# A change to a kernel

A Trainium2 kernel in Tile. Each change is traced through the code before it is run; then its result is given, and at the end why.

## The inputs

From the reference program:

~~~python
D_MODEL = 1024
BATCH = 1
SEQ = 512
DEPTH = 1
ATTN_HEADS = 8
ATTN_HEAD_DIM = 64
ATTN_WIDTH = ATTN_HEADS * ATTN_HEAD_DIM
KV_LATENT = 128
IDX_HEADS = 8
IDX_HEAD_DIM = 64
TOPK_MAX = 256
Q_BLOCK = 128
POOL_WINDOWS = (2, 4, 8, 16)
POOL_GROUP = 128
POOL_WIDTH = len(POOL_WINDOWS) * POOL_GROUP
N_EXPERTS = 32
TOP_K_EXPERTS = 4
D_FF = 1024
SWIGLU_LIMIT = 7.0
SWIGLU_ALPHA = 1.702
MOE_BLOCK = 128
DEEPNORM_ALPHA = (2.0 * DEPTH) ** 0.25
DEEPNORM_BETA = (8.0 * DEPTH) ** -0.25
LN_EPS = 1e-5
N_MOD = 6
IN_SIZES = (ATTN_WIDTH, KV_LATENT, IDX_HEADS * IDX_HEAD_DIM, IDX_HEAD_DIM, IDX_HEADS, POOL_WIDTH, 2 * D_MODEL)
IN_COLS = sum(IN_SIZES)
kernel_name = 'hybrid_dsa_pool_moe_deepnorm_block'
_drawn_inputs = setup_inputs
def setup_inputs(seed: int = 0) -> dict:
    key = jax.random.key(seed)
    ks = jax.random.split(key, 24)
    f32 = jnp.float32
    L, D, E, F, R = DEPTH, D_MODEL, N_EXPERTS, D_FF, KV_LATENT
    nrm = lambda k, shape, s: jax.random.normal(k, shape, f32) * s
    return {
        'x': nrm(ks[0], (BATCH, SEQ, D), 1.0),
        'c': nrm(ks[1], (BATCH, D), 1.0),
        'w_ada': nrm(ks[2], (L, D, N_MOD * D), 0.5 * D ** -0.5),
        'b_ada': nrm(ks[3], (L, N_MOD * D), 0.01),
        'w_in': nrm(ks[4], (L, D, IN_COLS), D ** -0.5),
        'kv_norm_g': 1.0 + nrm(ks[5], (L, R), 0.02),
        'w_uk': nrm(ks[6], (L, R, ATTN_HEADS, ATTN_HEAD_DIM), R ** -0.5),
        'w_uv': nrm(ks[7], (L, R, ATTN_HEADS, ATTN_HEAD_DIM), R ** -0.5),
        'w_pool_group': nrm(ks[8], (L, len(POOL_WINDOWS), POOL_GROUP, POOL_GROUP), POOL_GROUP ** -0.5),
        'pool_scale': 1.0 + nrm(ks[9], (L, POOL_WIDTH), 0.02),
        'w_branch_attn': nrm(ks[10], (L, ATTN_WIDTH, D), ATTN_WIDTH ** -0.5),
        'w_branch_pool': nrm(ks[11], (L, POOL_WIDTH, D), POOL_WIDTH ** -0.5),
        'w_out': nrm(ks[12], (L, D, D), D ** -0.5 * DEEPNORM_BETA),
        'ln1_g': 1.0 + nrm(ks[13], (L, D), 0.02),
        'ln1_b': nrm(ks[14], (L, D), 0.02),
        'w_router': nrm(ks[15], (L, D, E), D ** -0.5),
        'b_router': nrm(ks[16], (L, E), 0.01),
        'w_gate_up': nrm(ks[17], (L, E, D, 2 * F), D ** -0.5),
        'b_gate_up': nrm(ks[18], (L, E, 2 * F), 0.01),
        'w_down': nrm(ks[19], (L, E, F, D), F ** -0.5 * DEEPNORM_BETA),
        'b_down': nrm(ks[20], (L, E, D), 0.01),
        'ln2_g': 1.0 + nrm(ks[21], (L, D), 0.02),
        'ln2_b': nrm(ks[22], (L, D), 0.02),
    }
def setup_inputs(seed=0):
    import zlib
    import numpy as np
    out = dict(_drawn_inputs(seed))
    spreads = {}
    factors = {'b_ada': 5.966,
     'kv_norm_g': 34.57,
     'pool_scale': 119.619,
     'b_router': 22.889,
     'b_gate_up': 55.741,
     'b_down': 39.512,
     'ln2_g': 21.023,
     'ln2_b': 21.408}
    for name, (base, spread) in spreads.items():
        noise = np.random.default_rng([zlib.crc32(name.encode()), seed]).standard_normal(out[name].shape)
        drawn = base * np.exp(spread * noise) if base else spread * noise
        out[name] = __import__('jax').numpy.asarray(drawn.astype(out[name].dtype))
    for name, factor in factors.items():
        out[name] = (out[name] * factor).astype(out[name].dtype)
    return out
~~~

## The kernel

This version passes the check below.

~~~python
from contextlib import ExitStack
import concourse.bass as bass
import concourse.tile as tile
from concourse import mybir
from concourse.masks import make_identity
from concourse._compat import with_exitstack
import concourse._compat as _compat
def _quiet(msg, *args, **kwargs):
    pass
_compat.warn_once_per_call_stack = _quiet
_compat.log.warn_once_per_call_stack = _quiet
bass.log.warn_once_per_call_stack = _quiet
F32 = mybir.dt.float32
FR = mybir.dt.float32r
BF = mybir.dt.bfloat16
I32 = mybir.dt.int32
AF = mybir.ActivationFunctionType
OP = mybir.AluOpType
AX = mybir.AxisListType
P = 128
S = 512
D = 1024
KD = D // P
NT = S // P
H = 8
HD = 64
R = 128
E = 32
FF = 1024
TOPK = 128
Q0, CK0, QI0, KI0, WI0, U0, G0 = 0, 512, 640, 1152, 1216, 1224, 1736
ALPHA = 2.0 ** 0.25
EPS = 1e-5
NEG = -3.0e38
TAKEN = -3.3e38
BIG = 1.0e30
LIMIT = 7.0
SWI = 1.702
@with_exitstack
def tile_hybrid_block(ctx, tc, x, c, w_ada, b_ada, w_in, kv_norm_g, w_uk, w_uv, w_pool_group,
                      pool_scale, w_branch_attn, w_branch_pool, w_out, ln1_g, ln1_b, w_router,
                      b_router, w_gate_up, b_gate_up, w_down, b_down, ln2_g, ln2_b, out, dbg=None):
    nc = tc.nc
    dbg = dbg or {}
    x2, out2 = x[0], out[0]
    w_ada, b_ada, w_in = w_ada[0], b_ada[0], w_in[0]
    w_gate_up, b_gate_up, w_down, b_down = w_gate_up[0], b_gate_up[0], w_down[0], b_down[0]
    psum = ctx.enter_context(tc.tile_pool(name="psum", bufs=1, space=bass.MemoryType.PSUM))
    consts = ctx.enter_context(tc.tile_pool(name="consts", bufs=1))
    stream = ctx.enter_context(tc.tile_pool(name="stream", bufs=1))
    dram = ctx.enter_context(tc.tile_pool(name="dram", bufs=1, space=bass.MemoryType.DRAM))
    keep = ctx.enter_context(tc.tile_pool(name="keep", bufs=1))
    RAW, WSP = 4, 2
    def bank(tag, shape=None, dt=F32):
        bufs = {"a": 4, "b": 2, "c": 2}[tag]
        return psum.tile(shape or [P, 512], dt, name="ps_" + tag, tag=tag, bufs=bufs)
    def raw_tile(shape):
        return stream.tile(shape, F32, name="raw", tag="raw", bufs=RAW)
    def split(src, shape):
        pair = ft.tile([P, 2] + shape[1:], FR, name="w_pair", tag="w_pair", bufs=WSP)
        hi, lo = pair[:, 0], pair[:, 1]
        nc.scalar.activation(hi, src, AF.Copy)
        nc.vector.tensor_sub(lo, src, hi.bitcast(F32))
        return hi, lo
    def dump(name, ap, view=None):
        if name in dbg:
            nc.sync.dma_start(dbg[name] if view is None else view(dbg[name]), ap)
    ident = consts.tile([P, P], F32, name="ident")
    make_identity(nc, ident)
    ones = consts.tile([P, P], F32, name="ones")
    nc.vector.memset(ones, 1.0)
    front = ExitStack()
    ft = front.enter_context(tc.tile_pool(name="front", bufs=1))
    def slot(shape, tag, dt=F32, bufs=1, name=None):
        return ft.tile(shape, dt, name=name or tag, tag=tag, bufs=bufs)
    cp = slot([12, P], "cp")
    nc.sync.dma_start(cp[0:8], c.rearrange("b (k p) -> (b k) p", p=P))
    nc.sync.dma_start(cp[8:12], pool_scale.rearrange("b (k p) -> (b k) p", p=P))
    bada = slot([12, 512], "bada")
    nc.sync.dma_start(bada, b_ada.rearrange("(n q) -> n q", q=512))
    x_t = []
    for t in range(NT):
        xt = keep.tile([P, D], F32, name=f"x_{t}", tag=f"x_{t}")
        nc.sync.dma_start(xt, x2[t * P:(t + 1) * P, :])
        x_t.append(xt)
    def load_ada(n, k):
        w = raw_tile([P, 2048])
        nc.sync.dma_start(w, w_ada[k * P:(k + 1) * P, n * 2048:(n + 1) * 2048])
        return w
    ada0 = [load_ada(0, k) for k in range(4)]
    dist = consts.tile([P, S], F32, name="dist")
    nc.gpsimd.iota(dist, pattern=[[1, S]], base=-(S - P), channel_multiplier=-1,
                   allow_small_or_imprecise_dtypes=True)
    negm = slot([P, P], "negm")
    nc.vector.tensor_scalar(negm, dist[:, S - P:], 0.0, NEG, op0=OP.is_gt, op1=OP.mult)
    inv_n = slot([P, 16], "inv_n")
    nc.gpsimd.iota(inv_n, pattern=[[1, 16]], base=1, channel_multiplier=0,
                   allow_small_or_imprecise_dtypes=True)
    cpT_ps = bank("c")
    nc.tensor.transpose(cpT_ps[:, 0:12], cp, ident[0:12, 0:12])
    cpT = consts.tile([P, 12], F32, name="cpT")
    nc.scalar.copy(cpT, cpT_ps[:, 0:12])
    sig_c = slot([P, 8], "sig_c")
    nc.scalar.activation(sig_c, cpT[:, 0:8], AF.Sigmoid)
    cond = slot([P, 8, 32], "cond")
    nc.vector.memset(cond, 0.0)
    nc.vector.tensor_mul(cond[:, :, 0], cpT[:, 0:8], sig_c)
    def ada_mm(n, tiles_of):
        ps = [bank("a") for _ in range(4)]
        for g in range(2):
            tiles = tiles_of(g)
            for b in range(4):
                for j in range(4):
                    nc.tensor.matmul(ps[b][32 * j:32 * j + 32, :], cond[:, 4 * g + j, :],
                                     tiles[j][:, b * 512:(b + 1) * 512], start=(g == 0), stop=(g == 1))
        part = slot([P, 4, 512], "C3", name="part")
        for b in range(4):
            t = part[:, b, :]
            if b % 2:
                nc.scalar.copy(t, ps[b])
            else:
                nc.vector.tensor_copy(t, ps[b])
        return part
    part = ada_mm(0, lambda g: ada0 if g == 0 else [load_ada(0, 4 + j) for j in range(4)])
    mod_ps = bank("c")
    for j in range(16):
        o = mod_ps[:, j:j + 1]
        cols = slice((j % 4) * P, (j % 4 + 1) * P)
        nc.tensor.matmul(o, part[:, j // 4, cols], ones[:, 0:1], start=True, stop=False)
        nc.tensor.matmul(o, bada[:, cols], ident[0:12, j // 4:j // 4 + 1], start=False, stop=True)
    mod1 = consts.tile([P, 16], F32, name="mod1")
    nc.vector.tensor_copy(mod1[:, 0:8], mod_ps[:, 0:8])
    nc.vector.tensor_scalar(mod1[:, 8:16], mod_ps[:, 8:16], 1.0, None, op0=OP.add)
    h_hi = [slot([P, 4, S], f"A{i}", FR, name="h_hi") for i in range(2)]
    h_lo = [slot([P, 4, S], f"A{i + 2}", FR, name="h_lo") for i in range(2)]
    xT = [slot([P, 4, S], f"B{i}", name="xT") for i in range(2)]
    for k in range(KD):
        ps = bank("c")
        for t in range(NT):
            nc.tensor.transpose(ps[:, t * P:(t + 1) * P], x_t[t][:, k * P:(k + 1) * P], ident)
        nc.scalar.copy(xT[k // 4][:, k % 4, :], ps)
    for k in range(KD):
        o, i = k // 4, k % 4
        v = xT[o][:, i, :]
        nc.vector.tensor_scalar(v, v, mod1[:, 8 + k:9 + k], mod1[:, k:k + 1], op0=OP.mult, op1=OP.add)
        nc.scalar.activation(h_hi[o][:, i, :], v, AF.Copy)
        nc.vector.tensor_sub(h_lo[o][:, i, :], v, h_hi[o][:, i, :].bitcast(F32))
    def hh(k):
        return h_hi[k // 4][:, k % 4, :]
    def hl(k):
        return h_lo[k // 4][:, k % 4, :]
    w_in_v = w_in.rearrange("(k p) n -> p k n", p=P)
    def proj(wh, wl):
        ps = bank("a")
        for k in range(KD):
            nc.tensor.matmul(ps, wh[:, k, :], hh(k), start=(k == 0), stop=False)
            nc.tensor.matmul(ps, wh[:, k, :], hl(k), start=False, stop=False)
            nc.tensor.matmul(ps, wl[:, k, :], hh(k), start=False, stop=(k == KD - 1))
        return ps
    def load_cols(col, width):
        w = raw_tile([P, KD, width])
        nc.sync.dma_start(w, w_in_v[:, :, col:col + width])
        return w
    kib = raw_tile([P, KD, 2 * HD])
    nc.sync.dma_start(kib[:, :, 0:HD], w_in_v[:, :, KI0:KI0 + HD])
    nc.sync.dma_start(kib[:, :, HD:], w_in_v[:, :, KI0:KI0 + HD])
    wh, wl = split(kib, [P, KD, P])
    ps = proj(wh, wl)
    kiT = slot([P, S], "kiT")
    nc.scalar.copy(kiT, ps)
    qiT = slot([P, 4, S], "C1", name="qiT")
    for g in range(2):
        w = load_cols(QI0 + g * 256, 256)
        for j in range(2):
            wh, wl = split(w[:, :, j * P:(j + 1) * P], [P, KD, P])
            ps = proj(wh, wl)
            nc.scalar.mul(qiT[:, 2 * g + j, :], ps, HD ** -0.5)
    ckw = raw_tile([P, KD, R])
    nc.sync.dma_start(ckw, w_in_v[:, :, CK0:CK0 + R])
    wiw = slot([P, KD, H], "wiw")
    nc.sync.dma_start(wiw, w_in_v[:, :, WI0:WI0 + H])
    kvg = slot([P, R], "kvg")
    nc.sync.dma_start(kvg, kv_norm_g.to_broadcast([P, R]))
    wh, wl = split(ckw, [P, KD, R])
    wi2 = slot([P, 2, KD, H], "wi2", FR)
    nc.scalar.activation(wi2[:, 0], wiw, AF.Copy)
    nc.vector.tensor_sub(wi2[:, 1], wiw, wi2[:, 0].bitcast(F32))
    wi = slot([P, NT, H], "wi")
    ckv = slot([P, NT, R], "ckv")
    ssum = slot([P, NT], "ssum")
    sq = slot([P, R], "sq")
    for t in range(NT):
        ts = slice(t * P, (t + 1) * P)
        ps, pw = bank("b"), bank("c")
        for k in range(KD):
            for o, vh, vl in ((ps[:, 0:R], wh, wl), (pw[:, 0:H], wi2[:, 0], wi2[:, 1])):
                nc.tensor.matmul(o, hh(k)[:, ts], vh[:, k, :], start=(k == 0), stop=False)
                nc.tensor.matmul(o, hh(k)[:, ts], vl[:, k, :], start=False, stop=False)
                nc.tensor.matmul(o, hl(k)[:, ts], vh[:, k, :], start=False, stop=(k == KD - 1))
        nc.vector.tensor_scalar(wi[:, t, :], pw[:, 0:H], H ** -0.5, None, op0=OP.mult)
        nc.scalar.activation(sq, ps[:, 0:R], AF.Square, accum_out=ssum[:, t:t + 1])
        nc.vector.tensor_copy(ckv[:, t, :], ps[:, 0:R])
    rms = slot([P, NT], "rms")
    nc.vector.tensor_scalar(rms, ssum, 1.0 / R, EPS, op0=OP.mult, op1=OP.add)
    nc.scalar.activation(rms, rms, AF.Sqrt)
    nc.vector.reciprocal(rms, rms)
    ckvT = slot([P, S], "ckvT")
    ps = bank("c")
    for t in range(NT):
        nc.vector.scalar_tensor_tensor(ckv[:, t, :], ckv[:, t, :], rms[:, t:t + 1], kvg,
                                       op0=OP.mult, op1=OP.mult)
        nc.tensor.transpose(ps[:, t * P:(t + 1) * P], ckv[:, t, :], ident)
    nc.scalar.copy(ckvT, ps)
    dsel = []
    for b in range(NT):
        n = (b + 1) * P
        d0 = dist[:, S - n:]
        dm = slot([P, n], f"dsel{b}", name="dsel")
        dsel.append(dm)
        if b == 0:
            nc.vector.tensor_scalar(dm, d0, 0.0, -BIG, op0=OP.is_gt, op1=OP.mult)
            nc.vector.tensor_add(dm, dm, d0)
            continue
        for h in range(H):
            hp = slice((h % 2) * HD, (h % 2 + 1) * HD)
            ps = bank("b")
            nc.tensor.matmul(ps[:, 0:n], qiT[hp, h // 2, b * P:(b + 1) * P], kiT[hp, 0:n],
                             start=True, stop=True)
            r = slot([P, S], "relu", bufs=2)
            nc.scalar.activation(r[:, 0:n], ps[:, 0:n], AF.Relu)
            if h == 0:
                nc.vector.tensor_scalar(dm, r[:, 0:n], wi[:, b, h:h + 1], None, op0=OP.mult)
            else:
                nc.vector.scalar_tensor_tensor(dm, r[:, 0:n], wi[:, b, h:h + 1], dm,
                                               op0=OP.mult, op1=OP.add)
        nc.vector.tensor_add(dm[:, n - P:n], dm[:, n - P:n], negm)
        for _ in range(TOPK // 8):
            m8 = slot([P, 8], "m8", bufs=2)
            nc.vector.max(m8, dm)
            nc.vector.match_replace(dm, m8, dm, TAKEN)
        nc.vector.tensor_scalar(dm, dm, TAKEN, BIG, op0=OP.is_equal, op1=OP.mult)
        nc.vector.scalar_tensor_tensor(dm, dm, -BIG, d0, op0=OP.add, op1=OP.add)
    mod_rows = dram.tile([4, D], F32, name="mod_rows")
    for n in range(1, 3):
        part = ada_mm(n, lambda g: [load_ada(n, 4 * g + j) for j in range(4)])
        for b in range(4):
            ps = bank("b")
            nc.tensor.matmul(ps[0:1, :], ones[:, 0:1], part[:, b, :], start=True, stop=False)
            nc.tensor.matmul(ps[0:1, :], ident[0:12, 4 * n + b:4 * n + b + 1], bada, start=False, stop=True)
            row = slot([1, 512], "relu", bufs=2, name="row")
            nc.scalar.copy(row, ps[0:1, :])
            i = 4 * (n - 1) + b
            nc.gpsimd.dma_start(mod_rows[i // 2:i // 2 + 1, (i % 2) * 512:(i % 2 + 1) * 512], row)
    qT = slot([P, 4, S], "C0", name="qT")
    for g in range(2):
        w = load_cols(Q0 + g * 256, 256)
        for j in range(2):
            wh, wl = split(w[:, :, j * P:(j + 1) * P], [P, KD, P])
            ps = proj(wh, wl)
            nc.scalar.copy(qT[:, 2 * g + j, :], ps)
    wpg = slot([P, 4, P], "wpg")
    nc.sync.dma_start(wpg, w_pool_group[0].rearrange("g c d -> c g d"))
    yp_hi = slot([P, 4, S], "C3", FR, name="yp_hi")
    yp_lo = slot([P, 4, S], "D1", FR, name="yp_lo")
    PAD = 16
    for g in range(4):
        if g % 2 == 0:
            w = load_cols(U0 + g * P, 256)
        wh, wl = split(w[:, :, (g % 2) * P:(g % 2 + 1) * P], [P, KD, P])
        ps = proj(wh, wl)
        win = 2 << g
        u = slot([P, PAD + S], "u", bufs=2)
        nc.gpsimd.memset(u[:, 0:PAD], 0.0)
        nc.scalar.copy(u[:, PAD:], ps)
        cur = u
        step = 1
        while step < win:
            nxt = slot([P, PAD + S], "usum", bufs=2)
            if 2 * step < win:
                nc.gpsimd.memset(nxt[:, 0:PAD], 0.0)
            nc.gpsimd.tensor_add(nxt[:, PAD:], cur[:, PAD:], cur[:, PAD - step:PAD + S - step])
            cur = nxt
            step *= 2
        pooled = slot([P, S], "relu", bufs=2, name="pooled")
        nc.vector.scalar_tensor_tensor(pooled, cur[:, PAD:], 1.0 / win, u[:, PAD:],
                                       op0=OP.mult, op1=OP.subtract)
        cnt = slot([P, 16], "cnt")
        nc.vector.tensor_scalar(cnt, inv_n, float(win), None, op0=OP.min)
        nc.vector.reciprocal(cnt, cnt)
        nc.vector.tensor_mul(cnt, cnt, cur[:, PAD:PAD + 16])
        nc.vector.tensor_sub(pooled[:, 0:16], cnt, u[:, PAD:PAD + 16])
        ps = bank("b")
        nc.tensor.matmul(ps, wpg[:, g, :], pooled, start=True, stop=True)
        sc = cpT[:, 8 + g:9 + g]
        nc.scalar.activation(yp_hi[:, g, :], ps, AF.Copy, scale=sc)
        nc.vector.scalar_tensor_tensor(yp_lo[:, g, :], ps, sc, yp_hi[:, g, :].bitcast(F32),
                                       op0=OP.mult, op1=OP.subtract)
    sig = [slot([P, 4, S], f"B{i}", name="sig") for i in range(4)]
    def gate_tile(n):
        return sig[n // 4][:, n % 4, :]
    def branch(wh, wl, vh, vl):
        ps = bank("a")
        for k in range(4):
            nc.tensor.matmul(ps, wh[:, k, :], vh[:, k, :], start=(k == 0), stop=False)
            nc.tensor.matmul(ps, wh[:, k, :], vl[:, k, :], start=False, stop=False)
            nc.tensor.matmul(ps, wl[:, k, :], vh[:, k, :], start=False, stop=(k == 3))
        return ps
    wba = w_branch_attn[0].rearrange("(k p) n -> p k n", p=P)
    wbp = w_branch_pool[0].rearrange("(k p) n -> p k n", p=P)
    for g in (4, 5, 6, 7, 0, 1, 2, 3):
        w = load_cols(G0 + g * 256, 256)
        if g >= 4 and g % 2 == 0:
            wb = raw_tile([P, 4, 512])
            nc.sync.dma_start(wb, wbp[:, :, (g - 4) * 256:(g - 2) * 256])
        for j in range(2):
            wh, wl = split(w[:, :, j * P:(j + 1) * P], [P, KD, P])
            ps = proj(wh, wl)
            n = 2 * g + j
            nc.scalar.activation(gate_tile(n), ps, AF.Sigmoid)
            if g >= 4 and j == 1:
                cs = (g % 2) * 256
                wh, wl = split(wb[:, :, cs:cs + 256], [P, 4, 256])
                for i in range(2):
                    ps = branch(wh[:, :, i * P:(i + 1) * P], wl[:, :, i * P:(i + 1) * P], yp_hi, yp_lo)
                    v = gate_tile(2 * g + i)
                    nc.vector.tensor_mul(v, ps, v)
    wuk = slot([P, 512], "relu", bufs=2, name="wuk")
    nc.sync.dma_start(wuk, w_uk[0].rearrange("r h d -> r (h d)"))
    wuv = slot([P, 512], "wpg", name="wuv")
    nc.sync.dma_start(wuv, w_uv[0].rearrange("r h d -> r (h d)"))
    ps = bank("c")
    for j in range(4):
        nc.tensor.transpose(ps[:, j * P:(j + 1) * P], wuk[:, j * P:(j + 1) * P], ident)
    wukT = slot([P, 4, P], "bada", name="wukT")
    nc.scalar.copy(wukT, ps.rearrange("p (j r) -> p j r", j=4))
    ya_hi = slot([P, 4, S], "C1", FR, name="ya_hi")
    ya_lo = slot([P, 4, S], "D1", FR, name="ya_lo")
    for b in range(NT):
        n = (b + 1) * P
        qs = slice(b * P, (b + 1) * P)
        ql = [slot([P, 4, P], "u", bufs=2, name="ql") for _ in range(2)]
        pse, pso = bank("b"), bank("b")
        for j in range(4):
            nc.tensor.matmul(pse[:, j * P:(j + 1) * P], wukT[0:HD, j, :], qT[0:HD, j, qs],
                             start=True, stop=True)
            nc.tensor.matmul(pso[:, j * P:(j + 1) * P], wukT[HD:, j, :], qT[HD:, j, qs],
                             start=True, stop=True)
        nc.scalar.mul(ql[0].rearrange("p j t -> p (j t)"), pse, HD ** -0.5)
        nc.scalar.mul(ql[1].rearrange("p j t -> p (j t)"), pso, HD ** -0.5)
        ya_ps = bank("c")
        for g in range(2):
            lg = slot([P, 4, S], f"A{g}", name="lg")
            mx = slot([P, 4], "mx", bufs=2)
            sm = slot([P, 4], "sm", bufs=2)
            for i in range(4):
                h = 4 * g + i
                ps = bank("a")
                nc.tensor.matmul(ps[:, 0:n], ql[h % 2][:, h // 2, :], ckvT[:, 0:n], start=True, stop=True)
                nc.vector.scalar_tensor_tensor(lg[:, i, 0:n], dsel[b], 2.0 ** -(h + 1), ps[:, 0:n],
                                               op0=OP.mult, op1=OP.add)
            nc.vector.tensor_reduce(mx, lg[:, :, 0:n], axis=AX.X, op=OP.max, negate=True)
            for i in range(4):
                nc.scalar.activation(lg[:, i, 0:n], lg[:, i, 0:n], AF.Exp, bias=mx[:, i:i + 1],
                                     accum_out=sm[:, i:i + 1])
            nc.vector.reciprocal(sm, sm)
            for i in range(4):
                nc.vector.tensor_scalar(lg[:, i, 0:n], lg[:, i, 0:n], sm[:, i:i + 1], None, op0=OP.mult)
            o_ps = bank("b")
            for s in range(b + 1):
                pt = bank("a")
                for i in range(4):
                    nc.tensor.transpose(pt[:, i * P:(i + 1) * P], lg[:, i, s * P:(s + 1) * P], ident)
                pT = slot([P, 512], "usum", bufs=2, name="pT")
                if s % 2:
                    nc.vector.tensor_copy(pT, pt)
                else:
                    nc.scalar.copy(pT, pt)
                nc.tensor.matmul(o_ps, ckv[:, s, :], pT, start=(s == 0), stop=(s == b))
            oT = slot([P, 512], "relu", bufs=2, name="oT")
            nc.scalar.copy(oT, o_ps)
            for i in range(4):
                h = 4 * g + i
                nc.tensor.matmul(ya_ps[(h % 2) * HD:(h % 2 + 1) * HD, (h // 2) * P:(h // 2 + 1) * P],
                                 wuv[:, h * HD:(h + 1) * HD], oT[:, i * P:(i + 1) * P],
                                 start=True, stop=True)
        ya_v = ya_ps.rearrange("p (j t) -> p j t", j=4)
        nc.scalar.activation(ya_hi[:, :, qs], ya_v, AF.Copy)
        nc.vector.tensor_sub(ya_lo[:, :, qs], ya_v, ya_hi[:, :, qs].bitcast(F32))
    m_hi = [slot([P, 4, S], f"A{i}", FR, name="m_hi") for i in range(2)]
    m_lo = [slot([P, 4, S], f"A{i + 2}", FR, name="m_lo") for i in range(2)]
    for n in range(KD):
        if n % 4 == 0:
            w = raw_tile([P, 4, 512])
            nc.sync.dma_start(w, wba[:, :, n * P:(n + 4) * P])
        if n % 2 == 0:
            wh, wl = split(w[:, :, (n % 4) * P:(n % 4 + 2) * P], [P, 4, 256])
        cs = slice((n % 2) * P, (n % 2 + 1) * P)
        ps = branch(wh[:, :, cs], wl[:, :, cs], ya_hi, ya_lo)
        m = slot([P, S], "relu", bufs=2, name="m")
        nc.vector.tensor_mul(m, ps, gate_tile(n))
        nc.vector.tensor_add(m, m, gate_tile(KD + n))
        mh, ml = m_hi[n // 4][:, n % 4, :], m_lo[n // 4][:, n % 4, :]
        nc.scalar.activation(mh, m, AF.Copy)
        nc.vector.tensor_sub(ml, m, mh.bitcast(F32))
    def brow(dst, src):
        nc.gpsimd.dma_start(dst, src.to_broadcast([P, D]))
    rows0 = slot([P, 2, D], "C0", name="rows0")
    rows1 = slot([P, 2, D], "C3", name="rows1")
    rows2 = slot([P, 2, D], "B0", name="rows2")
    gate1, sh2, sc2, g1, b1 = rows0[:, 0], rows0[:, 1], rows2[:, 0], rows1[:, 0], rows1[:, 1]
    brow(gate1, mod_rows[0:1, :])
    brow(g1, ln1_g)
    brow(b1, ln1_b)
    brow(sh2, mod_rows[1:2, :])
    brow(sc2, mod_rows[2:3, :])
    nc.vector.tensor_scalar(sc2, sc2, 1.0, None, op0=OP.add)
    xr = x_t
    wo = w_out[0].rearrange("(k p) n -> p k n", p=P)
    for g in range(4):
        w = raw_tile([P, KD, 256])
        nc.sync.dma_start(w, wo[:, :, g * 256:(g + 1) * 256])
        parts = [split(w[:, 4 * i:4 * i + 4, :], [P, 4, 256]) for i in range(2)]
        cs = slice(g * 256, (g + 1) * 256)
        for t in range(NT):
            ts = slice(t * P, (t + 1) * P)
            ps = bank("a")
            o = ps[:, 0:256]
            for k in range(KD):
                wh, wl = parts[k // 4]
                a_hi, a_lo = m_hi[k // 4][:, k % 4, ts], m_lo[k // 4][:, k % 4, ts]
                nc.tensor.matmul(o, a_hi, wh[:, k % 4, :], start=(k == 0), stop=False)
                nc.tensor.matmul(o, a_hi, wl[:, k % 4, :], start=False, stop=False)
                nc.tensor.matmul(o, a_lo, wh[:, k % 4, :], start=False, stop=(k == KD - 1))
            r = slot([P, 256], "relu", bufs=2, name="r")
            nc.vector.tensor_mul(r, o, gate1[:, cs])
            nc.vector.scalar_tensor_tensor(xr[t][:, cs], xr[t][:, cs], ALPHA, r, op0=OP.mult, op1=OP.add)
    eps = consts.tile([P, 1], F32, name="eps")
    nc.vector.memset(eps, EPS)
    wrt = slot([P, KD, E], "wrt")
    nc.sync.dma_start(wrt, w_router[0].rearrange("(k p) e -> p k e", p=P))
    brt = slot([P, E], "brt")
    nc.sync.dma_start(brt, b_router.to_broadcast([P, E]))
    h2_rows = dram.tile([S, D], F32, name="h2_rows")
    rl = keep.tile([P, NT, E], F32, name="rl")
    def normalized(pool, v, n):
        st = pool.tile([P, 2, 6], F32, name="ln_st", tag="ln_st", bufs=2)
        mv = pool.tile([P, 2], F32, name="ln_mv", tag="ln_mv", bufs=2)
        rs = pool.tile([P, 2], F32, name="ln_rs", tag="ln_rs", bufs=2)
        for i in range(2):
            nc.vector.bn_stats(st[:, i, :], v[:, i * 512:(i + 1) * 512])
        nc.vector.bn_aggr(mv, st)
        nc.scalar.activation(rs[:, 0:1], mv[:, 1:2], AF.Sqrt, bias=eps)
        nc.vector.reciprocal(rs[:, 0:1], rs[:, 0:1])
        nc.vector.scalar_tensor_tensor(rs[:, 1:2], mv[:, 0:1], -1.0, rs[:, 0:1], op0=OP.mult, op1=OP.mult)
        nc.scalar.activation(n, v, AF.Identity, scale=rs[:, 0:1], bias=rs[:, 1:2])
    for t in range(NT):
        v = xr[t]
        dump("r1", v, lambda a: a[t * P:(t + 1) * P, :])
        n = slot([P, D], "B1", name="ln_n")
        normalized(ft, v, n)
        nc.vector.tensor_mul(n, n, g1)
        nc.vector.tensor_add(v, n, b1)
        h2 = slot([P, D], ("B2", "B3")[t % 2], name="h2")
        nc.vector.tensor_mul(h2, v, sc2)
        nc.vector.tensor_add(h2, h2, sh2)
        nc.sync.dma_start(h2_rows[t * P:(t + 1) * P, :], h2)
        dump("h2", h2, lambda a: a[t * P:(t + 1) * P, :])
        hT = slot([P, KD, P], "D1", name="h2T")
        for i in range(2):
            ps = bank("c")
            for k in range(4):
                nc.tensor.transpose(ps[:, k * P:(k + 1) * P], h2[:, (4 * i + k) * P:(4 * i + k + 1) * P], ident)
            nc.scalar.copy(hT[:, 4 * i:4 * i + 4, :].rearrange("p k t -> p (k t)"), ps)
        ps = bank("b", [P, E])
        for k in range(KD):
            nc.tensor.matmul(ps, hT[:, k, :], wrt[:, k, :], start=(k == 0), stop=(k == KD - 1))
        nc.vector.tensor_add(rl[:, t, :], ps, brt)
    mask = keep.tile([P, NT, E], F32, name="mask")
    gate = keep.tile([P, NT, E], F32, name="gate")
    top = keep.tile([P, NT, 8], F32, name="top")
    pick = keep.tile([P, NT, 8], F32, name="pick")
    ntop = keep.tile([P, NT], F32, name="ntop")
    gsum = keep.tile([P, NT], F32, name="gsum")
    nc.vector.memset(pick, -NEG)
    for t in range(NT):
        nc.vector.max(top[:, t, :], rl[:, t, :])
        nc.vector.tensor_copy(pick[:, t, 0:4], top[:, t, 0:4])
        nc.vector.match_replace(mask[:, t, :], pick[:, t, :], rl[:, t, :], TAKEN)
        nc.vector.tensor_scalar(ntop[:, t:t + 1], top[:, t, 0:1], -1.0, None, op0=OP.mult)
        nc.scalar.activation(gate[:, t, :], rl[:, t, :], AF.Exp, bias=ntop[:, t:t + 1])
    nc.vector.tensor_scalar(mask, mask, TAKEN, None, op0=OP.is_equal)
    for t in range(NT):
        nc.vector.scalar_tensor_tensor(gate[:, t, :], gate[:, t, :], 1.0, mask[:, t, :], op0=OP.mult,
                                       op1=OP.mult, accum_out=gsum[:, t:t + 1])
    nc.vector.reciprocal(gsum, gsum)
    for t in range(NT):
        nc.vector.tensor_scalar(gate[:, t, :], gate[:, t, :], gsum[:, t:t + 1], None, op0=OP.mult)
    dump("G", gate, lambda a: a.rearrange("(t p) e -> p t e", p=P))
    before = keep.tile([P, P], BF, name="before")
    nc.vector.tensor_scalar(before, dist[:, S - P:], 0.0, None, op0=OP.is_gt)
    ones_b = keep.tile([P, P], BF, name="ones_b")
    nc.vector.memset(ones_b, 1.0)
    mask_b = keep.tile([P, NT, E], BF, name="mask_b")
    nc.vector.tensor_copy(mask_b, mask)
    pos_ps = bank("c", [P, NT, E])
    for t in range(NT):
        nc.tensor.matmul(pos_ps[:, t, :], before, mask_b[:, t, :], start=True, stop=(t == 0))
        for u in range(t):
            nc.tensor.matmul(pos_ps[:, t, :], ones_b, mask_b[:, u, :], start=False, stop=(u == t - 1))
    pos1 = keep.tile([P, NT, E], F32, name="pos1")
    nc.vector.scalar_tensor_tensor(pos1, pos_ps, 1.0, mask, op0=OP.add, op1=OP.mult)
    cnt_ps = bank("c", [P, E])
    for t in range(NT):
        nc.tensor.matmul(cnt_ps, ones_b, mask_b[:, t, :], start=(t == 0), stop=(t == NT - 1))
    count = keep.tile([P, E], F32, name="count")
    nc.scalar.copy(count, cnt_ps)
    tok = keep.tile([P, NT, 2], F32, name="tok")
    nc.gpsimd.iota(tok[:, :, 0], pattern=[[1, NT]], base=0, channel_multiplier=0,
                   allow_small_or_imprecise_dtypes=True)
    nc.gpsimd.iota(tok[:, :, 1], pattern=[[0, NT]], base=0, channel_multiplier=1,
                   allow_small_or_imprecise_dtypes=True)
    slots = keep.tile([P, P], BF, name="slots")
    nc.vector.tensor_scalar(slots, dist[:, S - P:], tok[:, 0, 1:2], 1.0, op0=OP.add, op1=OP.add)
    spare = keep.tile([P, 1], F32, name="spare")
    nc.vector.tensor_scalar(spare, tok[:, 0, 1:2], float(S), None, op0=OP.add)
    AUXN = 6
    def fill_aux(aux, g, n):
        gf = keep.tile([P, NT, n], F32, name=f"gf{n}")
        for t in range(NT):
            nc.vector.memset(aux[:, t, :, 0], float(t))
        nc.vector.tensor_copy(aux[:, :, :, 1], tok[:, :, 1:2].to_broadcast([P, NT, n]))
        nc.vector.tensor_copy(aux[:, :, :, 2], g)
        nc.vector.tensor_sub(gf, g, aux[:, :, :, 2])
        nc.vector.tensor_copy(aux[:, :, :, 3], gf)
        nc.vector.tensor_sub(gf, gf, aux[:, :, :, 3])
        nc.vector.tensor_copy(aux[:, :, :, 4], gf)
        nc.vector.memset(aux[:, :, :, 5], 1.0)
    aux = keep.tile([P, NT, E, AUXN], BF, name="aux")
    fill_aux(aux, gate, E)
    front.close()
    mp = ctx.enter_context(tc.tile_pool(name="moe", bufs=1))
    def mt(shape, tag, dt=F32, bufs=1, name=None):
        return mp.tile(shape, dt, name=name or tag, tag=tag, bufs=bufs)
    acc_rows = dram.tile([S + P, D], F32, name="acc_rows")
    zero = mt([P, D], "y", bufs=2, name="zero")
    nc.vector.memset(zero, 0.0)
    for t in range(NT + 1):
        nc.sync.dma_start(acc_rows[t * P:(t + 1) * P, :], zero)
    bias = []
    for name, src, n in (("bias_gu", b_gate_up, 2 * FF), ("bias_dn", b_down, D)):
        v = mt([2 * E, n], "xT", bufs=2, name="bias_v")
        nc.sync.dma_start(v[0:E], src)
        nc.sync.dma_start(v[E:], src)
        hl2 = mt([2 * E, n], name, FR)
        tmp = mt([2 * E, n], "aT", bufs=2, name="bias_t")
        nc.scalar.activation(hl2, v, AF.Copy)
        nc.vector.tensor_sub(tmp, v, hl2.bitcast(F32))
        nc.vector.tensor_copy(hl2[E:], tmp[E:])
        bias.append(hl2)
    bias_gu, bias_dn = bias
    pick_e = keep.tile([2 * E, E], FR, name="pick_e")
    nc.vector.tensor_add(pick_e, ident[0:2 * E, 0:E], ident[0:2 * E, E:2 * E])
    def slots_of(cols, aux_of, n):
        ps = bank("c", [P, n, AUXN])
        for i in range(n):
            oh = mt([P, NT, P], "oh", BF, bufs=2)
            for t in range(NT):
                nc.vector.tensor_scalar(oh[:, t, :], slots, cols(i)[:, t:t + 1], None, op0=OP.is_equal)
            for t in range(NT):
                nc.tensor.matmul(ps[:, i, :], oh[:, t, :], aux_of(i, t), start=(t == 0), stop=(t == NT - 1))
        v = mt([P, n, AUXN], f"sl_v{n}", bufs=2)
        nc.vector.tensor_copy(v, ps)
        rd = mt([P, n], f"sl_rd{n}", I32, bufs=2)
        nc.vector.scalar_tensor_tensor(rd, v[:, :, 0], float(P), v[:, :, 1], op0=OP.mult, op1=OP.add)
        gt = mt([P, n], f"sl_g{n}", bufs=2)
        nc.vector.tensor_add(gt, v[:, :, 2], v[:, :, 3])
        nc.vector.tensor_add(gt, gt, v[:, :, 4])
        un = mt([P, n], f"sl_u{n}", bufs=2)
        nc.vector.tensor_scalar(un, v[:, :, 5], -1.0, 1.0, op0=OP.mult, op1=OP.add)
        nc.vector.tensor_scalar(un, un, spare, None, op0=OP.mult)
        wr = mt([P, n], f"sl_wr{n}", I32, bufs=2)
        nc.vector.tensor_add(wr, un, rd)
        return rd, wr, gt
    def tokens(rd):
        xg = mt([P, D], "xg")
        nc.gpsimd.indirect_dma_start(out=xg, out_offset=None, in_=h2_rows[:, :],
                                     in_offset=bass.IndirectOffsetOnAxis(ap=rd, axis=0))
        return xg
    def half_T(src, pair, i):
        ps = bank("c", [P, 4, P])
        for k in range(4):
            nc.tensor.transpose(ps[:, k, :], src[:, k * P:(k + 1) * P], ident)
        ks = slice(4 * i, 4 * i + 4)
        nc.scalar.activation(pair[:, 0, ks, :], ps, AF.Copy)
        nc.vector.tensor_sub(pair[:, 1, ks, :], ps, pair[:, 0, ks, :].bitcast(F32))
    def split_T(src, tag):
        pair = mt([P, 2, KD, P], tag, FR, bufs=2)
        for i in range(2):
            half_T(src[:, i * 512:(i + 1) * 512], pair, i)
        return pair
    RAW2 = 3
    def raw2(i):
        if i % (RAW + RAW2) < RAW:
            return raw_tile([P, 2048])
        return mt([P, 2048], "raw2", bufs=RAW2)
    AHEAD = 2
    class Stream:
        def __init__(self, sources):
            self.sources, self.ready, self.n = list(sources), [], 0
        def fetch(self):
            if self.n == len(self.sources):
                return
            w = raw2(self.n)
            src, a = self.sources[self.n]
            nc.sync.dma_start(w.rearrange("p (a n) -> p a n", a=a) if a > 1 else w, src)
            hi = mt([P, 2048], "w_hi", FR, bufs=AHEAD + 1)
            lo = mt([P, 2048], "w_lo", FR, bufs=AHEAD + 1)
            nc.scalar.activation(hi, w, AF.Copy)
            nc.vector.tensor_sub(lo, w, hi.bitcast(F32))
            self.ready.append((hi, lo))
            self.n += 1
        def next(self):
            while len(self.ready) < AHEAD + 1 and self.n < len(self.sources):
                self.fetch()
            return self.ready.pop(0)
    def three(ps, a, k, w, n, last):
        hi, lo = w
        for j in range(4 // n):
            for part, m in ((1, hi), (0, hi), (0, lo)):
                for i in range(n):
                    cs = slice((j * n + i) * 512, (j * n + i + 1) * 512)
                    nc.tensor.matmul(ps[i], a[:, part, k + j, :], m[:, cs], start=False,
                                     stop=last and part == 0 and m is lo and j == 4 // n - 1)
    def gate_up(xT, ws, sel, between=None):
        ps = [bank("a") for _ in range(4)]
        for i in range(4):
            nc.tensor.matmul(ps[i], sel, bias_gu[:, i * 512:(i + 1) * 512], start=True, stop=False)
        for k in range(KD):
            three(ps, xT, k, ws.next(), 4, k == KD - 1)
            for f in (between or {}).get(k, ()):
                f()
        return ps
    one = mt([P, 1], "one")
    nc.vector.memset(one, 1.0)
    def swiglu(ps):
        pair = mt([P, 2, KD, P], "aT", FR, bufs=2)
        act = []
        for i in range(2):
            g, l, s = (mt([P, 512], n, bufs=2) for n in ("sw_g", "sw_l", "sw_s"))
            nc.vector.tensor_scalar(g, ps[i], LIMIT, None, op0=OP.min)
            nc.scalar.activation(l, ps[2 + i], AF.Identity, bias=one)
            nc.gpsimd.tensor_scalar(l, l, LIMIT + 1.0, 1.0 - LIMIT, op0=OP.min, op1=OP.max)
            nc.scalar.activation(s, g, AF.Sigmoid, scale=SWI)
            nc.gpsimd.tensor_mul(l, l, g)
            nc.gpsimd.tensor_mul(l, l, s)
            act.append(l)
        return pair, act
    def down(aT, ws, sel, gt, wr):
        ps = [bank("b") for _ in range(2)]
        for i in range(2):
            nc.tensor.matmul(ps[i], sel, bias_dn[:, i * 512:(i + 1) * 512], start=True, stop=False)
        for q in range(KD // 2):
            three(ps, aT, 2 * q, ws.next(), 2, q == KD // 2 - 1)
        y = mt([P, D], "y", bufs=2)
        for i in range(2):
            nc.scalar.activation(y[:, i * 512:(i + 1) * 512], ps[i], AF.Copy, scale=gt)
        nc.gpsimd.indirect_dma_start(out=acc_rows[:, :], out_offset=bass.IndirectOffsetOnAxis(ap=wr, axis=0),
                                     in_=y, in_offset=None, compute_op=OP.add)
    def gu_src(e):
        return [(w_gate_up[e, k * P:(k + 1) * P, :], 1) for k in range(KD)]
    def dn_src(e):
        return [(w_down[e, q * 2 * P:(q + 1) * 2 * P, :].rearrange("(a p) n -> p a n", p=P), 2)
                for q in range(KD // 2)]
    NB = 4
    lists = {}
    def batch(b):
        lists[b] = slots_of(lambda i: pos1[:, :, b * NB + i], lambda i, t: aux[:, t, b * NB + i, :], NB)
    def of(e):
        rd, wr, gt = lists[e // NB]
        i = e % NB
        return rd[:, i:i + 1], wr[:, i:i + 1], gt[:, i:i + 1]
    def halves(srcs, pair):
        return [lambda i=i: half_T(srcs[i], pair, i) for i in range(2)]
    def next_tokens(e):
        xg = tokens(of(e)[0])
        pair = mt([P, 2, KD, P], "xT", FR, bufs=2)
        return pair, halves([xg[:, i * 512:(i + 1) * 512] for i in range(2)], pair)
    batch(0)
    xT, steps = next_tokens(0)
    for f in steps:
        f()
    pend, steps_a = None, []
    order = gu_src(0)
    for e in range(1, E):
        order += gu_src(e) + dn_src(e - 1)
    ws = Stream(order + dn_src(E - 1))
    for e in range(E):
        sel = pick_e[:, e:e + 1].to_broadcast([2 * E, P])
        between = {2: steps_a[:1], 3: steps_a[1:]}
        if e % NB == 0 and e + NB < E:
            between[4] = [lambda e=e: batch(e // NB + 1)]
        if e + 1 < E:
            xT_next, steps = next_tokens(e + 1)
            between.update({5: steps[:1], 6: steps[1:]})
        ps = gate_up(xT, ws, sel, between)
        aT, act = swiglu(ps)
        steps_a = halves(act, aT)
        if pend:
            down(*pend)
        _, wr, gt = of(e)
        pend = (aT, ws, sel, gt, wr)
        xT = xT_next
    for f in steps_a:
        f()
    down(*pend)
    more = keep.tile([P, 3, E], F32, name="more")
    nc.vector.tensor_scalar(more[:, 0], count, float(P), None, op0=OP.is_gt)
    for i in (2, 3):
        nc.vector.scalar_tensor_tensor(more[:, 0], count, float(i * P), more[:, 0], op0=OP.is_gt, op1=OP.add)
    cur, step = 0, 1
    nc.vector.tensor_copy(more[:, 1], more[:, 0])
    src = 1
    while step < E:
        dst = 3 - src
        nc.vector.tensor_copy(more[:, dst, 0:step], more[:, src, 0:step])
        nc.vector.tensor_add(more[:, dst, step:], more[:, src, step:], more[:, src, 0:E - step])
        src, step = dst, step * 2
    cum = more[:, src]
    total = keep.tile([P, 1], I32, name="total")
    nc.vector.tensor_copy(total, cum[:, E - 1:E])
    exps = keep.tile([P, E], F32, name="exps")
    nc.gpsimd.iota(exps, pattern=[[1, E]], base=0, channel_multiplier=0, allow_small_or_imprecise_dtypes=True)
    row32 = keep.tile([P, 1], F32, name="row32")
    nc.vector.tensor_scalar(row32, tok[:, 0, 1:2], float(E), -float(E), op0=OP.is_ge, op1=OP.mult)
    nc.vector.tensor_add(row32, row32, tok[:, 0, 1:2])
    jt = keep.tile([P, 1], F32, name="jt")
    nc.vector.memset(jt, 0.0)
    n_more = nc.values_load(total[0:1, 0:1], min_val=0, max_val=S * 4 // (P + 1))
    with tc.For_i(0, n_more, 1):
        le = mt([P, E], "x_le")
        ex = mt([P, 4], "x_ex")
        nc.vector.tensor_scalar(le, cum, jt, None, op0=OP.is_le)
        nc.vector.tensor_reduce(ex[:, 0:1], le, axis=AX.X, op=OP.add)
        nc.vector.tensor_mul(le, le, more[:, 0])
        nc.vector.tensor_reduce(ex[:, 1:2], le, axis=AX.X, op=OP.add)
        nc.vector.tensor_sub(ex[:, 1:2], jt, ex[:, 1:2])
        nc.vector.tensor_scalar(ex[:, 2:3], ex[:, 1:2], 1.0, float(P), op0=OP.add, op1=OP.mult)
        ei = mt([P, 1], "x_ei", I32)
        nc.vector.tensor_copy(ei, ex[:, 0:1])
        eq = mt([P, E], "x_eq")
        nc.vector.tensor_scalar(eq, exps, ex[:, 0:1], None, op0=OP.is_equal)
        pv = mt([P, NT], "x_pv")
        gv = mt([P, NT], "x_gv")
        scr = mt([P, E], "x_scr", bufs=2)
        for t in range(NT):
            nc.vector.scalar_tensor_tensor(scr, pos1[:, t, :], 1.0, eq, op0=OP.mult, op1=OP.mult,
                                           accum_out=pv[:, t:t + 1])
            nc.vector.scalar_tensor_tensor(scr, gate[:, t, :], 1.0, eq, op0=OP.mult, op1=OP.mult,
                                           accum_out=gv[:, t:t + 1])
        nc.vector.tensor_scalar(pv, pv, ex[:, 2:3], None, op0=OP.subtract)
        ax = mt([P, NT, 1, AUXN], "x_ax", BF)
        fill_aux(ax, gv.rearrange("p (t o) -> p t o", o=1), 1)
        rd, wr, gt = slots_of(lambda i: pv, lambda i, t: ax[:, t, 0, :], 1)
        sl = mt([2 * E, 1], "x_sl", FR)
        nc.vector.tensor_scalar(sl, row32[0:2 * E], ex[0:2 * E, 0:1], None, op0=OP.is_equal)
        sel = sl.to_broadcast([2 * E, P])
        er = nc.values_load(ei[0:1, 0:1], engines=[mybir.EngineType.SP], min_val=0, max_val=E - 1)
        xT = split_T(tokens(rd), "xT")
        one_e = bass.ds(er, 1)
        ws = Stream([(w_gate_up[one_e, k * P:(k + 1) * P, :].rearrange("o p n -> p (o n)"), 1)
                     for k in range(KD)]
                    + [(w_down[one_e, q * 2 * P:(q + 1) * 2 * P, :].rearrange("o (a p) n -> p (o a) n", p=P), 2)
                       for q in range(KD // 2)])
        ps = gate_up(xT, ws, sel)
        aT, act = swiglu(ps)
        for f in halves(act, aT):
            f()
        down(aT, ws, sel, gt, wr)
        nc.vector.tensor_scalar(jt, jt, 1.0, None, op0=OP.add)
    gate2, g2, b2 = (mt([P, D], "w_hi", bufs=3, name=n) for n in ("gate2", "g2", "b2"))
    nc.gpsimd.dma_start(gate2, mod_rows[3:4, :].to_broadcast([P, D]))
    nc.gpsimd.dma_start(g2, ln2_g.to_broadcast([P, D]))
    nc.gpsimd.dma_start(b2, ln2_b.to_broadcast([P, D]))
    for t in range(NT):
        ts = slice(t * P, (t + 1) * P)
        y = mt([P, D], "y", bufs=2)
        nc.sync.dma_start(y, acc_rows[ts, :])
        dump("y", y, lambda a: a[ts, :])
        nc.vector.tensor_mul(y, y, gate2)
        nc.vector.scalar_tensor_tensor(y, xr[t], ALPHA, y, op0=OP.mult, op1=OP.add)
        n = mt([P, D], "xg", name="n")
        normalized(mp, y, n)
        nc.vector.tensor_mul(n, n, g2)
        nc.gpsimd.tensor_add(n, n, b2)
        nc.sync.dma_start(out2[ts, :], n)
_INS = ['x', 'c', 'w_ada', 'b_ada', 'w_in', 'kv_norm_g', 'w_uk', 'w_uv', 'w_pool_group', 'pool_scale',
        'w_branch_attn', 'w_branch_pool', 'w_out', 'ln1_g', 'ln1_b', 'w_router', 'b_router',
        'w_gate_up', 'b_gate_up', 'w_down', 'b_down', 'ln2_g', 'ln2_b']
_OUTS = [((1, 512, 1024), 'float32')]
def kernel(**inputs):
    import numpy as np
    import concourse.bacc as bacc
    from concourse.bass_utils import run_bass_kernel_spmd
    nc = bacc.Bacc("TRN2", target_bir_lowering=False, num_devices=1)
    arrays, args = {}, []
    for name in _INS:
        a = np.ascontiguousarray(inputs[name])
        arrays[f"in_{name}_dram"] = a
        args.append(nc.dram_tensor(f"in_{name}_dram", a.shape, mybir.dt.from_np(a.dtype),
                                   kind="ExternalInput").ap())
    for i, (shape, dtype) in enumerate(_OUTS):
        args.append(nc.dram_tensor(f"out_{i}_dram", shape, mybir.dt.from_np(np.dtype(dtype)),
                                   kind="ExternalOutput").ap())
    with tile.TileContext(nc) as tc:
        tile_hybrid_block(tc, *args)
    r = run_bass_kernel_spmd(nc, [arrays], core_ids=[0])
    return r.results[0]["out_0_dram"]
~~~

## The check

Each version is built for the chip and then run in the instruction-level simulator with its race detector on. The run must end, and the outputs must be finite and agree with the reference within bounds. A version can fail by a data race, a semaphore race, a deadlock, NaN or inf, wrong values, a read of memory that it has not written, or a refusal by the build. The simulator fills memory that was never written with NaN and refuses most reads of bytes that still belong to an earlier tile. Tile gives a tile its slot at its first write; tiles of one tag take their slots in the order in which the code first writes them, while other ready work may be reordered; a deadlock over slots is found when the kernel is built. The race detector takes semaphore waits and drains, with what follows from them, as order. Queue order serves between TensorE's matmuls and transposes, except in the row-tile case below; on another engine it does not order a compute instruction's write after an earlier compute instruction's read, whatever the distance. It also counts as data races, when nothing orders them, two engines on one PSUM bank and 32-partition quadrant, reads included; two matmuls from different row tiles of one tiling mode into one bank and quadrant; and two Pool instructions in which different Q7 cores both read or both write the same 16 partitions, the cores being counted from each operand's start partition. A wait on an engine's compute instruction covers its earlier compute instructions. Most reads of SBUF or PSUM bytes last written under another tensor's name are refused, padding included.

## Change 1, to the kernel above

~~~diff
--- before.py
+++ after.py
@@ -538,6 +538,7 @@
     aux = keep.tile([P, NT, E, AUXN], BF, name="aux")
     fill_aux(aux, gate, E)
     front.close()
+    ctx.enter_context(tc.manual_schedule())
     mp = ctx.enter_context(tc.tile_pool(name="moe", bufs=1))
     def mt(shape, tag, dt=F32, bufs=1, name=None):
         return mp.tile(shape, dt, name=name or tag, tag=tag, bufs=bufs)
@@ -587,16 +588,21 @@
                                      in_offset=bass.IndirectOffsetOnAxis(ap=rd, axis=0))
         return xg
     def half_T(src, pair, i):
-        ps = bank("c", [P, 4, P])
-        for k in range(4):
-            nc.tensor.transpose(ps[:, k, :], src[:, k * P:(k + 1) * P], ident)
-        ks = slice(4 * i, 4 * i + 4)
-        nc.scalar.activation(pair[:, 0, ks, :], ps, AF.Copy)
-        nc.vector.tensor_sub(pair[:, 1, ks, :], ps, pair[:, 0, ks, :].bitcast(F32))
+        ps = []
+        def turn():
+            ps.append(bank("c", [P, 4, P]))
+            for k in range(4):
+                nc.tensor.transpose(ps[0][:, k, :], src[:, k * P:(k + 1) * P], ident)
+        def parts():
+            ks = slice(4 * i, 4 * i + 4)
+            nc.scalar.activation(pair[:, 0, ks, :], ps[0], AF.Copy)
+            nc.vector.tensor_sub(pair[:, 1, ks, :], ps[0], pair[:, 0, ks, :].bitcast(F32))
+        return turn, parts
     def split_T(src, tag):
         pair = mt([P, 2, KD, P], tag, FR, bufs=2)
         for i in range(2):
-            half_T(src[:, i * 512:(i + 1) * 512], pair, i)
+            for f in half_T(src[:, i * 512:(i + 1) * 512], pair, i):
+                f()
         return pair
     RAW2 = 3
     def raw2(i):
@@ -606,21 +612,28 @@
     AHEAD = 2
     class Stream:
         def __init__(self, sources):
-            self.sources, self.ready, self.n = list(sources), [], 0
+            self.sources, self.ready, self.loaded, self.n = list(sources), [], [], 0
+        def load(self, upto):
+            while self.n < min(upto, len(self.sources)):
+                w = raw2(self.n)
+                src, a = self.sources[self.n]
+                nc.sync.dma_start(w.rearrange("p (a n) -> p a n", a=a) if a > 1 else w, src)
+                self.loaded.append(w)
+                self.n += 1
         def fetch(self):
-            if self.n == len(self.sources):
+            if not self.loaded:
+                self.load(self.n + RAW + RAW2)
+            if not self.loaded:
                 return
-            w = raw2(self.n)
-            src, a = self.sources[self.n]
-            nc.sync.dma_start(w.rearrange("p (a n) -> p a n", a=a) if a > 1 else w, src)
+            w = self.loaded.pop(0)
             hi = mt([P, 2048], "w_hi", FR, bufs=AHEAD + 1)
             lo = mt([P, 2048], "w_lo", FR, bufs=AHEAD + 1)
             nc.scalar.activation(hi, w, AF.Copy)
             nc.vector.tensor_sub(lo, w, hi.bitcast(F32))
             self.ready.append((hi, lo))
-            self.n += 1
+            self.load(self.n + 1)
         def next(self):
-            while len(self.ready) < AHEAD + 1 and self.n < len(self.sources):
+            while len(self.ready) < AHEAD + 1 and (self.loaded or self.n < len(self.sources)):
                 self.fetch()
             return self.ready.pop(0)
     def three(ps, a, k, w, n, last):
@@ -680,7 +693,7 @@
         i = e % NB
         return rd[:, i:i + 1], wr[:, i:i + 1], gt[:, i:i + 1]
     def halves(srcs, pair):
-        return [lambda i=i: half_T(srcs[i], pair, i) for i in range(2)]
+        return [f for i in range(2) for f in half_T(srcs[i], pair, i)]
     def next_tokens(e):
         xg = tokens(of(e)[0])
         pair = mt([P, 2, KD, P], "xT", FR, bufs=2)
@@ -696,12 +709,12 @@
     ws = Stream(order + dn_src(E - 1))
     for e in range(E):
         sel = pick_e[:, e:e + 1].to_broadcast([2 * E, P])
-        between = {2: steps_a[:1], 3: steps_a[1:]}
+        between = {1: steps_a[0:1], 2: steps_a[1:3], 3: steps_a[3:]}
         if e % NB == 0 and e + NB < E:
-            between[4] = [lambda e=e: batch(e // NB + 1)]
+            between[7] = [lambda e=e: batch(e // NB + 1)]
         if e + 1 < E:
             xT_next, steps = next_tokens(e + 1)
-            between.update({5: steps[:1], 6: steps[1:]})
+            between.update({4: steps[0:1], 5: steps[1:3], 6: steps[3:]})
         ps = gate_up(xT, ws, sel, between)
         aT, act = swiglu(ps)
         steps_a = halves(act, aT)
~~~

### Trace

1. The hunks in order.
 - `ctx.enter_context(tc.manual_schedule())` is entered after `front.close()`, so it covers everything from the expert section on.
 - `half_T` now returns `turn` (four transposes into a "c" bank) and `parts` (the ScalarE and VectorE readers of that bank). `split_T` runs both in turn.
 - `Stream` separates `load` (DMA into tags "raw", 4 slots, and "raw2", 3 slots) from `fetch` (the split into "w_hi" and "w_lo", 3 slots each).
 - `halves` gives four closures instead of two.
 - The expert loop spreads the closures over `k` = 1, 2, 3 and 4, 5, 6, and moves `batch` from `k` = 4 to `k` = 7.

2. `Stream`, first trips. The first `next()` finds `loaded` empty and runs `self.load(self.n + RAW + RAW2)`, which is 7 loads. Indices 0 to 3 take "raw" and 4 to 6 take "raw2". `fetch` pops tile 0, writes hi and lo, and then calls `self.load(self.n + 1)` for index 7. Since 7 % 7 = 0, that is "raw" again, reusing the slot of tile 0, whose two readers were written just before. Fetches 1 and 2 load indices 8 and 9. Every reload stands after the readers of the tile it replaces.

3. `Stream`, middle and end. The main stream has 32 × 12 = 384 sources. With `n` = 384, `load` adds nothing and `loaded` drains from 7 to 0. The condition `(self.loaded or self.n < len(self.sources))` then stops the loop, and `ready` holds the remainder. Each expert consumes 8 entries in `gate_up` and 4 in `down`, with order gu(0), then gu(e) and dn(e-1), then dn(31). That agrees with the calls, so no wrong weights and no pop from an empty list.

4. "w_hi" in written order. Three pairs are fetched and pair 0 is popped. Its matmuls in `three` are written before the following `next()` fetches pair 3 into pair 0's slot. The slot's last readers precede its new writer, so this tag is safe even in strict code order.

5. The transposes. Does any "c" bank have a reader behind a third allocation? At `k` = 1 `turn` 0 runs; at `k` = 2, `parts` 0 then `turn` 1; at `k` = 3, `parts` 1. The xT closures repeat that at 4, 5 and 6, and `batch` takes a bank at 7. At most two are live, against `"c": 2`. The list `ps` is private to each `half_T` call, so `turn` and `parts` see the same bank. The slices `steps_a[0:1]`, `[1:3]`, `[3:]` cover all four closures. Closed.

6. "xg", "aT" and "sw_l". "xg" has one slot; expert e+1's tile is read by the turns at `k` = 4 and 5, before the next call of `tokens`. "sw_l" has two slots, and expert e-1's two tiles are read at `k` = 1 and 2 of trip e, before `swiglu(ps)` of trip e writes new ones. "aT" has two slots: expert e's pair is first written in trip e+1, when e-1's was last read by `down(*pend)` in trip e. All are released ahead of reuse in code order.

7. What does the schedule change leave to the builder? Before it, ready work could move past an instruction waiting for a slot. By its name, `manual_schedule` takes the written order as each engine's order; the body of that call is not printed. The Trainium skill's PSUM page states that the ScalarE, VectorE and GpSimdE queues are strict FIFO, so a blocked VectorE instruction holds all VectorE work behind it. Every slot must therefore be released by instructions that can finish ahead of its next writer.

8. The lists of `batch`. `sl_g4` and `sl_wr4` have `bufs=2`. `batch(0)` before the loop takes slot 0. At e = 0, `batch(1)` takes slot 1. At e = 4, `between[7]` runs `batch(2)`, the third tile of each tag, which needs slot 0 back. Who still reads the tiles of batch 0?

9. At e = 4, `pend` was set in trip 3 by `_, wr, gt = of(e)` with e = 3, and 3 // 4 = 0, so `gt` and `wr` are slices of `lists[0]`. Their readers are in `down`: `nc.scalar.activation(y[...], ps[i], AF.Copy, scale=gt)` and the scatter with `ap=wr`. `down(*pend)` for expert 3 is written after `gate_up(xT, ws, sel, between)` and `swiglu(ps)` of trip 4, and `batch(2)` is inside that `gate_up`. So the last reader of the slot follows its next writer in the code.

10. Does the chain close into a cycle? `nc.vector.tensor_add(gt, v[:, :, 2], v[:, :, 3])` of `batch(2)` waits on VectorE for the `scale=gt` activation of expert 3. That activation needs the `down` matmuls. Those need `swiglu`'s place in the order passed and further weight pairs from `ws.next()`, whose `nc.vector.tensor_sub(lo, w, hi.bitcast(F32))` sits on VectorE behind the waiting `tensor_add`. At the end of gate_up(4) only two pairs are ready, while `down` takes four, so at least the last two need VectorE. `swiglu`'s `nc.vector.tensor_scalar(g, ps[i], LIMIT, ...)` is also behind it, and ScalarE's Sigmoid of `g`, standing before the activation, waits for that. The cycle closes.

11. Would `k` = 4 have been different? The old place also lay before `down(3)`, yet there the waiting `batch` instructions could be overtaken by the weight splits, `swiglu` and `down`. The fixed order removes that escape. Moving the call to 7 still leaves it before `down(*pend)`.

12. The other batch tags. `sl_v4` and `sl_u4` are read only inside `slots_of`. `sl_rd4` of batch 0 is last needed for expert 3's tokens in trip 2. Only `sl_g4` and `sl_wr4` outlive the boundary.

13. The dynamic loop. Its `Stream` has 12 sources, `split_T` and `halves` run at once, and `slots_of(..., 1)` uses its own tags `sl_*1`, with `down` in the same trip. No similar overlap appears.

14. Weighing. The slot cycle at e = 4 does not depend on data or on timing, and it is met when slots are assigned during the build, ahead of any simulated run. The only opening is that `manual_schedule` might still permit overtaking, which the printed lines do not show. The forecast is a deadlock over the `sl_g4` slot (and `sl_wr4` behind it).

Verdict before the run: it deadlocks (chance of passing: 10 in 100).

### Result

The version deadlocked.

~~~text
DeadlockException: Deadlock detected!
Tile sl_g4_4904 (needed by I-4905, InstTensorTensor from kernel.py::577) is waiting for a slot of tag 'sl_g4' (without tag= or offset=, a tile's tag is its name) of pool 'moe' (bufs=2); all of that tag's slots are held by sl_g4_3528, sl_g4_3793.
Tile raw2_4939 (needed by I-4940, InstDMACopy from kernel.py::620) is waiting for a slot of tag 'raw2' (without tag= or offset=, a tile's tag is its name) of pool 'moe' (bufs=3); all of that tag's slots are held by raw2_4713, raw2_4736, raw2_4849.
If the tiles on a line above must be live at the same time, raise bufs= for their tag or give some of them another tag.
  line 827, in kernel: with tile.TileContext(nc) as tc:
~~~

## Trying a fix

Steps 8 to 10 found it: sl_g4_4904 is batch(2)'s gt, I-4905 its first tensor_add, and sl_g4_3528 and sl_g4_3793 the lists of batches 0 and 1. raw2_4939 waits in consequence. Three live lists need three slots, for sl_wr4 likewise; the placement at k = 7 stays.

~~~diff
--- before.py
+++ after.py
@@ -574,5 +574,5 @@
         rd = mt([P, n], f"sl_rd{n}", I32, bufs=2)
         nc.vector.scalar_tensor_tensor(rd, v[:, :, 0], float(P), v[:, :, 1], op0=OP.mult, op1=OP.add)
-        gt = mt([P, n], f"sl_g{n}", bufs=2)
+        gt = mt([P, n], f"sl_g{n}", bufs=3)
         nc.vector.tensor_add(gt, v[:, :, 2], v[:, :, 3])
         nc.vector.tensor_add(gt, gt, v[:, :, 4])
@@ -580,5 +580,5 @@
         nc.vector.tensor_scalar(un, v[:, :, 5], -1.0, 1.0, op0=OP.mult, op1=OP.add)
         nc.vector.tensor_scalar(un, un, spare, None, op0=OP.mult)
-        wr = mt([P, n], f"sl_wr{n}", I32, bufs=2)
+        wr = mt([P, n], f"sl_wr{n}", I32, bufs=3)
         nc.vector.tensor_add(wr, un, rd)
         return rd, wr, gt
~~~

With three slots batch(2) no longer waits for expert 3's down. The next reuse, batch(3) in trip 8, follows down(3) in trip 4. The extra slots cost 16 bytes per partition for each n = 4 tag and 4 for each n = 1 tag, before padding, against several KiB counted free. The other tags release in written order. A second fault hidden behind the build stop, such as a race in the dynamic loop, is the remaining risk. Chance of passing: 88 in 100.

The patched version passed the check.

The run confirms that the extra slots let the build finish and the check pass; the patched version was not run on a chip. The patch cures the fault for the check and keeps the whole change, `batch` at `k` = 7 included, giving up only a little SBUF. The two `bufs=3` hunks were not tested singly, so the one for `sl_wr4` rests on the code. By the code, calling `batch` after `down(*pend)` in the same trip would also put the last readers first; that was not run.

## Why change 1 failed

The deciding rule comes from the message and the code: with all slots of a tag held, a new tile waits for a release, and a release that itself needs work held behind the waiting write on an engine's fixed order cannot come. In the kernel before the change `batch(2)` also stood before expert 3's `down`, at `k` = 4, but ready work could be reordered past the waiting instruction. That the new call keeps the written order is read from its name, since its body is not printed.

On a chip. The build stops while the instructions are being ordered, so no program exists and nothing reaches a chip.

The trace in hindsight. Steps 8 to 10 decided it, and they hold. Recounted: 7 first loads, 32 × 12 = 384 sources, two ready pairs at the end of `gate_up` against four taken by `down`. Step 7 inferred from the name that `manual_schedule` keeps the written order; the `sl_g4` deadlock, and the pass with `manual_schedule` kept once the two tags had a third slot, support this and bear on the doubt in step 14. The message does not name `sl_wr4`, which step 14 puts behind `sl_g4`. The trace did not foresee the `raw2` line. Step 13's dynamic loop keeps its lines in the patched version, apart from the larger `bufs` of its `sl_g1` and `sl_wr1`.

To carry over. When a change fixes the instruction order, check for each tag with limited `bufs` whether the last reader of the tile being replaced is written before the new tile's first write. A reader written later deadlocks if, through its data, a slot or its engine's order, it needs that write or work held behind it, and no other slot of the tag can come free; one that needs neither can still release the slot. Include readers deferred by software pipelining, such as a `pend` that runs one trip later.
